# A change to a kernel

A Trainium2 kernel in Tile for eight cores. Each change is traced through the code before it is run; then its result is given, and at the end why.

## The inputs

From the reference program:

~~~python
D_MODEL = 2048
BATCH = 1
SEQ = 256
DEPTH = 1
HEAD_DIM = 64
ATTN_WIDTH = D_MODEL // 2
N_Q_HEADS = ATTN_WIDTH // HEAD_DIM
N_KV_HEADS = N_Q_HEADS // 4
GQA_GROUP = N_Q_HEADS // N_KV_HEADS
N_BRANCH = 3
CMP_LEN = 32
CMP_STRIDE = 16
CMP_OVERLAP = CMP_LEN // CMP_STRIDE
SLC_LEN = 64
SLC_TOPK = 16
WINDOW = 512
Q_BLOCK = 64
CONV_CHANNELS = D_MODEL - ATTN_WIDTH
CONV_TAPS = 31
D_MIX = ATTN_WIDTH + CONV_CHANNELS
D_FF = ((8 * D_MODEL // 3 + 255) // 256) * 256
FFN_CONV_TAPS = 3
N_BUCKETS = 32
MAX_DISTANCE = 128
NORM_EPS = 1e-6
NEG_INF = -1e30
Q_COLS = ATTN_WIDTH
KV_COLS = N_BRANCH * 2 * N_KV_HEADS * HEAD_DIM
GATE_COLS = N_BRANCH * N_Q_HEADS
CONV_IN_COLS = 2 * CONV_CHANNELS
IN_COLS = Q_COLS + KV_COLS + GATE_COLS + CONV_IN_COLS
kernel_name = "hymba_nsa_conformer_convffn"
_drawn_inputs = setup_float32
def setup_float32(seed: int = 0) -> dict:
    key = jax.random.key(0)
    ks = jax.random.split(key, 18)
    f32 = jnp.float32
    nrm = lambda k, shape, s: jax.random.normal(k, shape, f32) * s
    return {
        "x": nrm(ks[0], (BATCH, SEQ, D_MODEL), 1.0),
        "rel_bias": nrm(ks[1], (N_BUCKETS, N_Q_HEADS), 0.5),
        "mix_norm_g": 1.0 + nrm(ks[2], (DEPTH, D_MODEL), 0.02),
        "w_in": nrm(ks[3], (DEPTH, D_MODEL, IN_COLS), D_MODEL ** -0.5),
        "cmp_pos": nrm(ks[4], (DEPTH, 2, CMP_LEN, HEAD_DIM), 0.1),
        "cmp_w1": nrm(ks[5], (DEPTH, 2, CMP_LEN * HEAD_DIM, HEAD_DIM), (CMP_LEN * HEAD_DIM) ** -0.5),
        "cmp_w2": nrm(ks[6], (DEPTH, 2, HEAD_DIM, HEAD_DIM), HEAD_DIM ** -0.5),
        "conv_w": nrm(ks[7], (DEPTH, CONV_TAPS, CONV_CHANNELS), CONV_TAPS ** -0.5),
        "conv_b": nrm(ks[8], (DEPTH, CONV_CHANNELS), 0.01),
        "conv_ln_g": 1.0 + nrm(ks[9], (DEPTH, CONV_CHANNELS), 0.02),
        "conv_ln_b": nrm(ks[10], (DEPTH, CONV_CHANNELS), 0.01),
        "w_out": nrm(ks[11], (DEPTH, D_MIX, D_MODEL), D_MIX ** -0.5),
        "ffn_norm_g": 1.0 + nrm(ks[12], (DEPTH, D_MODEL), 0.02),
        "w_up": nrm(ks[13], (DEPTH, D_MODEL, 2 * D_FF), D_MODEL ** -0.5),
        "ffn_conv_w": nrm(ks[14], (DEPTH, FFN_CONV_TAPS, 2 * D_FF), FFN_CONV_TAPS ** -0.5),
        "ffn_conv_b": nrm(ks[15], (DEPTH, 2 * D_FF), 0.01),
        "w_down": nrm(ks[16], (DEPTH, D_FF, D_MODEL), D_FF ** -0.5),
        "final_norm_g": 1.0 + nrm(ks[17], (D_MODEL,), 0.02),
    }
def setup_float32(seed=0):
    import zlib
    import numpy as np
    out = dict(_drawn_inputs(seed))
    spreads = {}
    factors = {'mix_norm_g': 5.15,
     'conv_b': 19.758,
     'conv_ln_g': 18.777,
     'conv_ln_b': 38.337,
     'ffn_norm_g': 4.195,
     'ffn_conv_b': 21.42,
     'final_norm_g': 22.551,
     'cmp_pos': 3.05}
    for name, (base, spread) in spreads.items():
        noise = np.random.default_rng([zlib.crc32(name.encode()), seed]).standard_normal(out[name].shape)
        drawn = base * np.exp(spread * noise) if base else spread * noise
        out[name] = __import__('jax').numpy.asarray(drawn.astype(out[name].dtype))
    for name, factor in factors.items():
        out[name] = (out[name] * factor).astype(out[name].dtype)
    return out
def setup_inputs():
    return {k: jnp.asarray(v).astype(jnp.bfloat16) for k, v in setup_float32(0).items()}
~~~

## The kernel

This version passes the check below. Parts that the changes do not touch are left out, as marked.

~~~python
import math
import ml_dtypes
import numpy as np
import concourse.bass as bass
import concourse.tile as tile
from concourse import mybir
BF = mybir.dt.bfloat16
F32 = mybir.dt.float32
ALU = mybir.AluOpType
ACT = mybir.ActivationFunctionType
AX = mybir.AxisListType
GROUPS = [list(range(8))]
EPS = 1e-6
NEG = -1e30
D = 2048
KT = 16
QC = 128
KVC = 192
FFH = 704
NB = 32
def input_shard_spec():
    ax = ("core_a", "core_b", "hbm")
    return {
        "rel_bias": (None, ax),
        "conv_w": (None, None, ax),
        "conv_b": (None, ax),
        "conv_ln_g": (None, ax),
        "conv_ln_b": (None, ax),
        "w_down": (None, ax, None),
    }
def _buckets(dist):
    n = np.maximum(dist, 0)
    nf = np.maximum(n, 1).astype(np.float32)
    half = NB // 2
    ratio = np.log(nf / np.float32(half)).astype(np.float32) / np.float32(math.log(128 / half))
    large = np.minimum(half + (ratio * np.float32(NB - half)).astype(np.int32), NB - 1)
    return np.where(n < half, n, large)
def _const_bf16():
    c = np.zeros((128, 640), np.float32)
    c[:, 0:128] = np.eye(128)
    c[:, 128:256] = np.eye(128)[::-1]
    dist = 255 - np.arange(384)
    buck = _buckets(dist)
    for m in range(384):
        if dist[m] >= 0:
            c[buck[m], 256 + m] = 1.0
        else:
            c[32, 256 + m] = 1.0
    return c.astype(ml_dtypes.bfloat16)
def _const_f32():
    c = np.zeros((128, 132), np.float32)
    grp = np.arange(128) // 8
    c[:, 0:128] = (grp[:, None] == grp[None, :]).astype(np.float32) / 2048.0
    c[:, 128] = (np.arange(128) >= 31).astype(np.float32)
    c[:, 129] = EPS * 256.0
    return c
def kernel(tc: tile.TileContext, ins: dict, outs: list) -> None:
    nc = tc.nc
    V, S, G, T, Y = nc.vector, nc.scalar, nc.gpsimd, nc.tensor, nc.sync
    cb_d = nc.inline_tensor(_const_bf16(), name="const_b")
    cf_d = nc.inline_tensor(_const_f32(), name="const_f")
    rscr = nc.dram_tensor("rscr", [2, 384], BF)
    x_d = ins["x"][0]
    win = ins["w_in"][0].rearrange("(k p) n -> p k n", p=128)
    wup_d = ins["w_up"][0].rearrange("(k p) n -> p k n", p=128)
    out_d = outs[0][0]
    E_ = mybir.EngineType
    ORDERED = {E_.PE, E_.DVE, E_.Activation, E_.Pool, E_.SP}
# ... lines 69 to 72 left out
    ):
        def st(name, shape, dt=BF, tag=None, bufs=1):
            if tag:
                return sb.tile(shape, dt, name=name, tag=tag, bufs=bufs)
            return sb.tile(shape, dt, name=name)
        def bank(shape, dt=F32, name="bank"):
            return pp.tile(shape, dt, name=name, tag="bank")
        def mm(out, lhsT, rhs, start, stop):
            return T.matmul(out, lhsT=lhsT, rhs=rhs, start=start, stop=stop, skip_group_check=True)
        def gate_on(load, inst):
            tc.add_manual_dep(load.ins, inst.ins.name,
                              mybir.DependencyInfo(mybir.DependencyClass.Sync, mybir.DependencyReason.DATA),
                              reason="leave the DMA engines to the exchange")
        ident = st("ident", [128, 128])
        anti_t = st("anti", [128, 128])
        onehot_t = st("onehot", [33, 384])
        cf = st("cf", [128, 132], F32)
        anti = anti_t[:]
        onehot = onehot_t[:]
        blk = cf[:, 0:128]
        valid0 = cf[:, 128:129]
        kvm = st("kvm", [128, 2, KVC])
        kva = st("kva", [128, 2, 8 * KVC])
        stm = st("stm", [128, 12], F32)
        sta = st("sta", [128, 8, 12], F32)
        r1 = [st(f"r1_{j}", [128, 8, 256]) for j in range(2)]
# ... lines 99 to 107 left out
        with coll as cc, tc.manual_schedule(engines=ORDERED):
            xt = [st(f"x_{t}", [128, D], tag="xo", bufs=2) for t in range(2)]
            Y.dma_start(out=xt[0][:], in_=x_d[0:128, :])
            Y.dma_start(out=ident[:], in_=cb_d[:, 0:128])
            gmr = st("gmr", [16, 128])
            Y.dma_start(out=gmr[:], in_=ins["mix_norm_g"][0].rearrange("(k p) -> k p", p=128))
            Y.dma_start(out=xt[1][:], in_=x_d[128:256, :])
            pid = Y.partition_id()
            gpid = G.partition_id()
            vpid = V.partition_id()
            wkv = st("wkv", [128, KT, KVC + 48])
            for i in range(4):
                Y.dma_start(out=wkv[:, 4 * i:4 * i + 4, 0:KVC],
                            in_=win[:, 4 * i:4 * i + 4, bass.ds(pid * KVC + 1024, KVC)])
            Y.dma_start(out=anti, in_=cb_d[:, 128:256])
            wcv = st("wcv", [128, KT, 256], tag="wA")
            wcv_loads = []
            for i in range(4):
                for hh in range(2):
                    wcv_loads.append(
                        Y.dma_start(out=wcv[:, 4 * i:4 * i + 4, 128 * hh:128 * hh + 128],
                                    in_=win[:, 4 * i:4 * i + 4, bass.ds(pid * 128 + (2608 + 1024 * hh), 128)]))
            wq = st("wq", [128, KT, QC])
            for i in range(4):
                Y.dma_start(out=wq[:, 4 * i:4 * i + 4, :],
                            in_=win[:, 4 * i:4 * i + 4, bass.ds(pid * QC, QC)])
            Y.dma_start(out=wkv[:, :, KVC:KVC + 48], in_=win[:, :, 2560:2608])
            w1 = st("w1", [128, 32, 128], tag="wB")
            w2k = st("w2k", [128, 128])
            w2v = st("w2v", [128, 64])
            relx = st("relx", [33, 2])
            ssx = st("ssx", [128, 2, 2], F32)
            mh = st("mh", [128, 2], F32)
            qz = st("qz", [128, 2, 256])
            hs = st("hs", [128, 384])
            pc = st("pc", [128, 2, 128])
            act = st("act", [128, 6, 256])
            up = st("up", [128, 30 + 256])
            sc = st("sc", [128, 2, 2, 15], F32)
            onef = st("onef", [128, 128], F32)
            ones = st("ones", [128, 128])
            warm = st("warm", [128, 1], F32)
            V.memset(warm[:], 0.0)
            S.activation(out=warm[:], in_=warm[:], func=ACT.Exp)
            V.memset(relx[32:33, :], NEG)
            V.memset(w2k[:], 0.0)
            V.memset(w2v[:], 0.0)
            V.memset(ssx[:], 0.0)
            V.memset(mh[:], -0.5)
            V.memset(w1[:], 0.0)
            V.memset(qz[:], 0.0)
            V.memset(hs[:], 0.0)
            V.memset(pc[:], 0.0)
# ... lines 161 to 165 left out
            for i in range(2):
                Y.dma_start(out=w1[64 * i:64 * i + 64, :, 64 * i:64 * i + 64],
                            in_=ins["cmp_w1"][0, i].rearrange("(l d) e -> d l e", d=64))
            Y.dma_start(out=cf[:], in_=cf_d[:, :])
            wo = st("wo", [128, 2, D])
            for i in (1, 0):
                Y.dma_start(out=wo[:, i, :], in_=ins["w_out"][0, bass.ds(pid * 128 + 1024 * i, 128), :])
            xres = st("xres", [128, 2, 256])
            for j in range(2):
                Y.dma_start(out=xres[:, j, :],
                            in_=x_d[bass.ds(pid * 16 + 128 * j, 16), :].rearrange("a (c f) -> (a c) f", c=8))
            gff = st("gff", [128, 256])
            Y.dma_start(out=gff[:], in_=ins["ffn_norm_g"][0].rearrange("(c f) -> c f", c=8)
                        .unsqueeze(0).to_broadcast([16, 8, 256]))
            wup = st("wup", [128, KT, 2 * FFH])
            wup_loads = []
            for k in range(KT):
                for hh in range(2):
                    wup_loads.append(
                        Y.dma_start(out=wup[:, k, hh * FFH:(hh + 1) * FFH],
                                    in_=wup_d[:, k, bass.ds(pid * FFH + 5632 * hh, FFH)]))
            gfi = st("gfi", [128, 256])
            Y.dma_start(out=gfi[:], in_=ins["final_norm_g"][:].rearrange("(c f) -> c f", c=8)
                        .unsqueeze(0).to_broadcast([16, 8, 256]))
            cvr = st("cvr", [34, 128])
            posr = st("posr", [32, 2, 64])
            G.dma_start(out=relx[0:32, :], in_=ins["rel_bias"][:, :])
            G.dma_start(out=onehot, in_=cb_d[0:33, 256:640])
            G.dma_start(out=posr[:], in_=ins["cmp_pos"][0].rearrange("t l d -> l t d"))
            G.dma_start(out=cvr[0:31, :], in_=ins["conv_w"][0])
            G.dma_start(out=cvr[31:32, :], in_=ins["conv_b"][:, :])
            G.dma_start(out=cvr[32:33, :], in_=ins["conv_ln_g"][:, :])
            G.dma_start(out=cvr[33:34, :], in_=ins["conv_ln_b"][:, :])
            fcr = st("fcr", [4, 2 * FFH])
            gmT = st("gmT", [128, 16], F32)
            rsx = st("rsx", [128, 2], F32)
            rsh = st("rsh", [128, 2], F32)
            xj = st("xj", [128, D], tag="xno", bufs=2)
            xj2 = st("xj2", [128, D], tag="xno", bufs=2)
            xT = st("xT", [128, KT, 256])
            H = D // 2
            b0 = bank([128, 128], BF)
            xb = [[bank([128, 4, 128], BF) for _ in range(4)], [bank([128, 8, 128], BF) for _ in range(2)]]
            def xslot(t, k):
                return xb[0][k // 4][:, k % 4, :] if t == 0 else xb[1][k % 2][:, k // 2, :]
            def xpose(t):
                for k in range(KT):
                    T.transpose(xslot(t, k), xt[t][:, k * 128:(k + 1) * 128], ident[:])
            def evac(t):
                for k in range(KT):
                    b = xslot(t, k)
                    o = xT[:, k, t * 128:(t + 1) * 128]
                    if (k >= 12 if t == 0 else k % 2 == 0):
                        S.activation(out=o, in_=b, func=ACT.Copy, scale=gmT[:, k:k + 1])
                    else:
                        V.tensor_scalar(out=o, in0=b, scalar1=gmT[:, k:k + 1], scalar2=None, op0=ALU.mult)
            S.activation(out=xj[:], in_=xt[0][:], func=ACT.Square, accum_out=ssx[:, 0, 0:1])
            T.transpose(b0[:, 0:16], gmr[:], ident[0:16, 0:16])
            V.tensor_copy(gmT[:], b0[:, 0:16])
            xpose(0)
            evac(0)
            xpose(1)
            evac(1)
            brr = bank([2, 384])
            mm(brr[:], relx[:], onehot, True, True)
            rrow = st("rrow", [2, 384])
            S.copy(out=rrow[:], in_=brr[:])
            G.dma_start(out=rscr[:, :], in_=rrow[:])
            S.activation(out=xj2[:, 0:H], in_=xt[1][:, 0:H], func=ACT.Square, accum_out=ssx[:, 1, 0:1])
            V.scalar_tensor_tensor(out=xj2[:, H:], in0=xt[1][:, H:], scalar=1.0, in1=xt[1][:, H:],
                                   op0=ALU.mult, op1=ALU.mult, accum_out=ssx[:, 1, 1:2])
            ssm = st("ssm", [128, 2], F32)
            V.tensor_tensor(out=ssm[:], in0=ssx[:, :, 0], in1=ssx[:, :, 1], op=ALU.add)
            V.tensor_scalar(out=ssm[:], in0=ssm[:], scalar1=1.0 / D, scalar2=EPS, op0=ALU.mult, op1=ALU.add)
            G.tensor_tensor(out=rsx[:], in0=ssm[:], in1=mh[:], op=ALU.pow)
            bkv = [bank([128, KVC]) for _ in range(2)]
            for k in range(KT):
                for t in range(2):
                    mm(bkv[t][:], xT[:, k, t * 128:(t + 1) * 128], wkv[:, k, 0:KVC], k == 0, k == KT - 1)
            S.activation(out=kvm[:, 0, :], in_=bkv[0][:], func=ACT.Copy, scale=rsx[:, 0:1])
            last = V.tensor_scalar(out=kvm[:, 1, :], in0=bkv[1][:], scalar1=rsx[:, 1:2], scalar2=None, op0=ALU.mult)
            for ld in wcv_loads[4:]:
                gate_on(ld, last)
            inc = cc.remote_dma_broadcast_einops(
                kva[:].rearrange("p t (r f) -> p t r f", r=8), kvm[:], remote_sem=cc.sems[0],
                repeat="R p t f -> S p t R f")
            cc.wait_inc(cc.sems[0], inc, acquire=[kva[:]])
            rr = st("rr", [128, 2, 256])
            rap = rscr[:, :]
            G.dma_start(out=rr[:], in_=bass.AP(rap.tensor, 0, [[1, 128], [384, 2], [1, 256]]))
            G.tensor_scalar(out=rsh[:], in0=rsx[:], scalar1=0.5, scalar2=None, op0=ALU.mult)
            b1 = bank([128, 256], BF)
            T.transpose(b1[:, 0:34], cvr[:], ident[0:34, 0:34])
            cvT = st("cvT", [128, 34], F32)
            V.tensor_copy(cvT[:], b1[:, 0:34])
            G.dma_start(out=w2k[0:64, 0:64], in_=ins["cmp_w2"][0, 0])
            G.dma_start(out=w2k[0:64, 64:128], in_=ins["cmp_w2"][0, 0])
            G.dma_start(out=w2v[64:128, :], in_=ins["cmp_w2"][0, 1])
            for hh in range(2):
                G.dma_start(out=fcr[0:3, hh * FFH:(hh + 1) * FFH],
                            in_=ins["ffn_conv_w"][0, :, bass.ds(gpid * FFH + 5632 * hh, FFH)])
                G.dma_start(out=fcr[3:4, hh * FFH:(hh + 1) * FFH],
                            in_=ins["ffn_conv_b"][:, bass.ds(gpid * FFH + 5632 * hh, FFH)])
            dgr = st("dgr", [128, 2, 128], F32)
            brb = bank([128, 256])
            for t in range(2):
                V.tensor_scalar(out=dgr[:, t, :], in0=ident[:], scalar1=rsx[:, t:t + 1], scalar2=None, op0=ALU.mult)
                mm(brb[:, t * 128:(t + 1) * 128], onef[:], dgr[:, t, :], t == 0, True)
            rb = st("rb", [128, 256], F32)
            S.copy(out=rb[:], in_=brb[:])
            cvh = st("cvh", [128, 34], F32)
            V.tensor_scalar(out=cvh[:], in0=cvT[:], scalar1=0.5, scalar2=None, op0=ALU.mult)
            dg = st("dg", [128, 32, 128], tag="wC")
            for k in range(32):
                src = cvh if k < 31 else cvT
                if k % 16 >= 11:
                    S.activation(out=dg[:, k, :], in_=ident[:], func=ACT.Copy, scale=src[:, k:k + 1])
                else:
                    V.tensor_scalar(out=dg[:, k, :], in0=ident[:], scalar1=src[:, k:k + 1], scalar2=None, op0=ALU.mult)
            bcv = bank([128, 2, 256])
            def conv_mm(k0, k1):
                for k in range(k0, k1):
                    for hh in range(2):
                        mm(bcv[:, hh, :], wcv[:, k, hh * 128:(hh + 1) * 128], xT[:, k, :],
                           k == 0 and hh == 0, k == KT - 1)
            posT = st("posT", [128, 32])
            sel = st("sel", [128, 2, 8, 64])
            kvv = kva[:].rearrange("p t (k f) -> p t k f", k=6)
            hoff = (vpid // 2) * 64
            thg = st("thg", [128, 256])
            gr = st("gr", [128, 256], F32)
            ar = st("ar", [128, 256], F32)
            bk = bank([128, 3, 256], BF)
            kT = st("kT", [128, 2, 256])
            tokT = st("tokT", [128, 256])
            tp = st("tp", [128, 2, 15, 16])
            bq = bank([128, 256])
            T.transpose(b1[:, 64:96], posr[:].rearrange("l t d -> l (t d)"), ident[0:32, 0:32])
            V.tensor_copy(posT[:], b1[:, 64:96])
            conv_mm(0, 8)
            V.tensor_copy(sel[:, :, 2:6:2, :], kvv[:, :, 2:6:2, bass.ds(hoff, 64)])
            V.tensor_copy(sel[:, :, 3:6:2, :], kvv[:, :, 2:6:2, bass.ds(hoff, 64)])
            V.tensor_copy(sel[:, :, 0:2, :], kvv[:, :, 0:2, bass.ds(hoff, 64)])
            V.tensor_copy(sel[:, :, 6:8, :], kvv[:, :, 3:6:2, bass.ds(hoff, 64)])
            for i in (1, 2, 0):
                for t in range(2):
                    T.transpose(bk[:, i, t * 128:(t + 1) * 128],
                                sel[:, t, 2 * i:2 * i + 2, :].rearrange("p a b -> p (a b)"), ident[:])
            S.copy(out=kT[:], in_=bk[:, 1:3, :])
            S.copy(out=tokT[:], in_=bk[:, 0, :])
            for i in range(2):
                V.tensor_tensor(out=tp[:, i], in0=tokT[:, 16 * i:16 * i + 240].rearrange("p (n l) -> p n l", l=16),
                                in1=posT[:, 16 * i:16 * i + 16].unsqueeze(1).to_broadcast([128, 15, 16]), op=ALU.add)
            conv_mm(8, 16)
            V.tensor_tensor(out=gr[:], in0=bcv[:, 1, :], in1=rb[:], op=ALU.mult)
            S.activation(out=thg[:], in_=gr[:], func=ACT.Tanh, scale=0.5)
            V.tensor_tensor(out=ar[:], in0=bcv[:, 0, :], in1=rb[:], op=ALU.mult)
            V.scalar_tensor_tensor(out=up[:, 30:], in0=thg[:], scalar=1.0, in1=ar[:], op0=ALU.add, op1=ALU.mult)
            bs0 = bank([128, 2, 2, 128])
            bs1 = [bank([128, 2, 256]) for _ in range(2)]
            for h in range(2):
                for i in range(2):
                    mm(bs0[:, h, i, :], anti, rr[:, h, 128:256], h == 0 and i == 0, False)
            for h in range(2):
                for i in range(2):
                    mm(bs1[h][:, i, :], anti, rr[:, h, :], i == 0, False)
            for k in range(KT):
                mm(bq[:], wq[:, k, :], xT[:, k, :], k == 0, k == KT - 1)
            for h in range(2):
                V.scalar_tensor_tensor(out=qz[64 * h:64 * h + 64, h, :], in0=bq[64 * h:64 * h + 64, :], scalar=0.125,
                                       in1=rb[64 * h:64 * h + 64, :], op0=ALU.mult, op1=ALU.mult)
            bg = bank([128, 2, 48])
            for t in range(2):
                for k in range(KT):
                    mm(bg[:, t, :], xT[:, k, t * 128:(t + 1) * 128], wkv[:, k, KVC:KVC + 48], t == 0 and k == 0,
                       k == KT - 1)
            for h in range(2):
                mm(bs0[:, h], qz[:, h, 0:128], kT[:, :, 0:128], False, True)
            for h in range(2):
                mm(bs1[h][:], qz[:, h, 128:256], kT[:], False, True)
            bcn = bank([128, 2, 128])
            def taps(t):
                for k in range(31):
                    mm(bcn[:, t, :], up[:, t * 128 + k:t * 128 + k + 128], dg[:, k, :], t == 0 and k == 0, False)
                mm(bcn[:, t, :], ones[:], dg[:, 31, :], False, True)
            taps(0)
            bh = bank([128, 15])
            for l in range(32):
                mm(bh[:], w1[:, l, :], tp[:, l // 16, :, l % 16], l == 0, l == 31)
            nm = st("nm", [128, 2, 2, 2], F32)
            nmc = st("nmc", [128, 2, 2], F32)
            sm = st("sm", [128, 2, 2, 2], F32)
            smc = st("smc", [128, 2, 2], F32)
            p1 = st("p1", [128, 2, 2, 256])
            p0 = st("p0", [128, 2, 2, 128])
            tg = st("tg", [128, 2, 48], F32)
            gate = st("gate", [128, 2, 2, 3], F32)
            V.tensor_reduce(out=nm[:, 0], in_=bs0[:], axis=AX.X, op=ALU.max, negate=True)
            for h in range(2):
                V.tensor_reduce(out=nm[:, 1, h], in_=bs1[h][:], axis=AX.X, op=ALU.max, negate=True)
            def exps(t, h):
                for i in range(2):
                    src = bs1[h][:, i, :] if t else bs0[:, h, i, :]
                    dst = p1[:, h, i, :] if t else p0[:, h, i, :]
                    S.activation(out=dst, in_=src, func=ACT.Exp, bias=nm[:, t, h, i:i + 1],
                                 accum_out=sm[:, t, h, i:i + 1])
            th = st("th", [128, 15], F32)
            gv = gate[:].rearrange("p t h b -> p t (h b)")
            cfs = st("cfs", [128, 2, 2, 2], F32)
            cfc = st("cfc", [128, 2, 2], F32)
# ... lines 376 to 379 left out
            bsc = bank([128, 2, 2, 16])
            def scale_p(t, eng):
                V.reciprocal(cfs[:, t], sm[:, t])
                V.tensor_tensor(out=cfs[:, t], in0=cfs[:, t], in1=gate[:, t, :, 1:3], op=ALU.mult)
                for h in range(2):
                    for i in range(2):
                        dst = p1[:, h, i, :] if t else p0[:, h, i, :]
                        eng.tensor_scalar(out=dst, in0=dst, scalar1=cfs[:, t, h, i:i + 1], scalar2=None, op0=ALU.mult)
            for t in range(2):
                S.activation(out=tg[:, t, :], in_=bg[:, t, :], func=ACT.Tanh, scale=rsh[:, t:t + 1])
            exps(0, 0)
            exps(0, 1)
            V.tensor_copy(gv, tg[:, :, bass.ds(vpid * 6, 6)])
            V.tensor_scalar(out=gv, in0=gv, scalar1=0.5, scalar2=0.5, op0=ALU.mult, op1=ALU.add)
            V.tensor_scalar(out=gate[:, 0, :, 0], in0=gate[:, 0, :, 0], scalar1=valid0, scalar2=None, op0=ALU.mult)
            V.bn_stats(out=stm[:, 0:6], in_=bcn[:, 0, :])
            S.activation(out=th[:], in_=bh[:], func=ACT.Tanh, scale=0.5)
            V.scalar_tensor_tensor(out=hs[:].rearrange("p (a b) -> p a b", b=192)[:, :, 0:15],
                                   in0=th[:].unsqueeze(1).to_broadcast([128, 2, 15]), scalar=1.0,
                                   in1=bh[:].unsqueeze(1).to_broadcast([128, 2, 15]), op0=ALU.add, op1=ALU.mult)
            exps(1, 0)
            mm(bkc[:, 0, 0:15], w2k[:], hs[:, 0:15], True, True)
            for i in range(2):
                mm(bkc[:, 1 + i, :], hs[:, 128 * i:128 * i + 128], w2v[:], False, True)
            S.mul(kcT[:], bkc[:, 0, 0:15], 0.5)
            S.mul(vc[:], bkc[:, 1:3, :], 0.5)
            exps(1, 1)
            for h in range(2):
                for t, (o, n) in enumerate(((159, 7), (31, 15))):
                    mm(bsc[:, t, h, 0:n], anti, rr[:, h, o::16], h == 0 and t == 0, False)
                    mm(bsc[:, t, h, 0:n], qz[:, h, t * 128:(t + 1) * 128], kcT[:, 0:n], False, True)
            taps(1)
            V.bn_stats(out=stm[:, 6:12], in_=bcn[:, 1, :])
            inc = cc.remote_dma_broadcast_einops(sta[:], stm[:], remote_sem=cc.sems[1], repeat="R p f -> S p R f")
            cc.wait_inc(cc.sems[1], inc, acquire=[sta[:]])
            scale_p(0, V)
            for t, n in ((0, 7), (1, 15)):
                V.tensor_reduce(out=nmc[:, t, :], in_=bsc[:, t, :, 0:n], axis=AX.X, op=ALU.max, negate=True)
            for t, n in ((0, 7), (1, 15)):
                V.tensor_tensor(out=sc[:, t, :, 0:n], in0=bsc[:, t, :, 0:n],
                                in1=nmc[:, t].unsqueeze(2).to_broadcast([128, 2, n]), op=ALU.add)
            S.activation(out=ec[:], in_=sc[:], func=ACT.Exp)
            scale_p(1, V)
            V.tensor_reduce(out=smc[:], in_=ec[:], axis=AX.X, op=ALU.add)
            V.reciprocal(cfc[:], smc[:])
            V.tensor_tensor(out=cfc[:], in0=cfc[:], in1=gate[:, :, :, 0], op=ALU.mult)
            V.tensor_tensor(out=pc[:].rearrange("p t (h n) -> p t h n", n=64)[:, :, :, 0:15], in0=ec[:],
                            in1=cfc[:].unsqueeze(3).to_broadcast([128, 2, 2, 15]), op=ALU.mult)
            bt0 = bank([128, 2, 2, 128], BF)
            pt0 = st("pt0", [128, 2, 2, 128])
            for h in range(2):
                for i in range(2):
                    T.transpose(bt0[:, h, i, :], p0[:, h, i, :], ident[:])
            S.copy(out=pt0[:], in_=bt0[:])
            pt1 = []
            for h in range(2):
                b = bank([128, 2, 2, 128], BF)
                for i in range(2):
                    for s in range(2):
                        T.transpose(b[:, i, s, :], p1[:, h, i, s * 128:(s + 1) * 128], ident[:])
                p = st(f"pt1_{h}", [128, 2, 2, 128])
                (V.tensor_copy if h else S.copy)(out=p[:], in_=b[:])
                pt1.append(p)
            bct = bank([128, 2, 128], BF)
            pct = st("pct", [128, 2, 128])
            for t in range(2):
                T.transpose(bct[:, t, :], pc[:, t, :], ident[:])
            S.copy(out=pct[:], in_=bct[:])
            bo = [bank([128, 128]) for _ in range(2)]
# ... lines 449 to 516 left out
            sum_first = []
            def sum1(j):
                mm(bx[j][:], ident[:], xres[:, j, :], True, False)
                for r in range(8):
                    i_ = mm(bx[j][:], ident[:], r1[j][:, r, :], False, r == 7)
                    if r == 0:
                        sum_first.append(i_)
                S.activation(out=junk[:], in_=bx[j][:], func=ACT.Square, accum_out=ss1[:, j:j + 1])
            def norm1(j):
                J = slice(j, j + 1)
                mm(bm[j][:], blk, ss1[:, J], True, True)
                V.tensor_scalar(out=ms1[:, J], in0=bm[j][:], scalar1=EPS, scalar2=None, op0=ALU.add)
                G.tensor_tensor(out=rs1[:, J], in0=ms1[:, J], in1=mh[:, 0:1], op=ALU.pow)
                V.scalar_tensor_tensor(out=h2[:, j, :], in0=bx[j][:], scalar=rs1[:, J], in1=gff[:],
                                       op0=ALU.mult, op1=ALU.mult)
            def send1(j):
                for b in range(2):
                    T.transpose(bht[j][:, b, :], h2[:, j, b * 128:(b + 1) * 128], ident[:])
                i_ = V.tensor_copy(h2m[j][:].rearrange("p (c b a) -> p c b a", c=8, b=2),
                                   bht[j][:].rearrange("p b (a c) -> p c b a", c=8))
                S.copy(out=x1b[:, j, :], in_=bx[j][:])
                inc = cc.remote_dma_broadcast_einops(h2a[:, j], h2m[j][:], remote_sem=cc.sems[(4, 9)[j]],
                                                     repeat="R p f -> S p R f")
                cc.wait_inc(cc.sems[(4, 9)[j]], inc, acquire=[h2a[:, j]])
                return i_
            sum1(0)
            norm1(0)
            sum1(1)
            send1(0)
            norm1(1)
            last = send1(1)
            for ld in wup_loads[12:16]:
                gate_on(ld, sum_first[1])
            for ld in wup_loads[16:]:
                gate_on(ld, last)
            wmx = st("wmx", [128, KT, 128])
            def wmx_copy(k):
                for hh in range(2):
                    V.tensor_copy(wmx[:, k:k + 4, 64 * hh:64 * hh + 64],
                                  wup[:, k:k + 4, hh * FFH + 640:hh * FFH + 704])
# ... lines 557 to 559 left out
            for k in range(6):
                n = 128 if k < 5 else 64
                Y.dma_start(out=wd[k][0:n, :], in_=ins["w_down"][0, k * 128:k * 128 + n, :])
            h2v = h2a[:].rearrange("p j r (k a) -> p k j r a", k=16)
# ... lines 564 to 567 left out
            uo[(5, 0)] = (ub[5][:, 0, :], True)
            def up_mm(i, hh, k, j=None):
                if i < 5:
                    w = wup[:, k, hh * FFH + i * 128:hh * FFH + (i + 1) * 128]
                else:
                    w = wmx[:, k, :]
                o, first = uo[(i, hh)]
                r = h2v[:, k]
                if j is not None:
                    o, r = o[:, j * 128:(j + 1) * 128], h2v[:, k, j]
                mm(o, w, r, k == 0 and first and j != 1, k == KT - 1)
            KA = 8
# ... lines 580 to 585 left out
            def tap(i, hh, n):
                src = uo[(i, hh)][0]
                c = sb.tile([128, 256], F32, name=f"c{hh}", tag=f"c{hh}", bufs=2)
                S.activation(out=c[:], in_=src, func=ACT.Identity, scale=fT[:, n, 2:3], bias=fT[:, n, 3:4])
                V.scalar_tensor_tensor(out=c[:, 1:], in0=src[:, 0:255], scalar=fT[:, n, 1:2], in1=c[:, 1:],
                                       op0=ALU.mult, op1=ALU.add)
                V.scalar_tensor_tensor(out=c[:, 2:], in0=src[:, 0:254], scalar=fT[:, n, 0:1], in1=c[:, 2:],
                                       op0=ALU.mult, op1=ALU.add)
                return c
            for i in order:
                sg = sb.tile([128, 256], F32, name="sg", tag="sg", bufs=2)
# ... lines 597 to 616 left out
            fo = st("fo", [128, 2, 256])
            def down_mm(bd, j, c, ks, first, last):
                for k in ks:
                    mm(bd[c][:], act[:, k, j * 128:(j + 1) * 128], wd[k][:, c * 512:(c + 1) * 512], k == first, k == last)
            def down_out(bd, j, c):
                (V.tensor_copy if c % 2 else S.copy)(out=o2[j][:, c * 512:(c + 1) * 512], in_=bd[c][:])
            def down_send(j):
                inc = cc.remote_dma_broadcast_einops(
                    r2[j][:], o2[j][:], remote_sem=cc.sems[5 + j],
                    rearrange="R (S a) (c f) -> S (a c) R f", sizes={"a": 16, "c": 8})
                cc.wait_inc(cc.sems[5 + j], inc, acquire=[r2[j][:]])
            def sum2(j):
                b = bank([128, 256])
                b2 = bank([128, 1])
                mm(b[:], ident[:], x1b[:, j, :], True, False)
                for r in range(8):
                    mm(b[:], ident[:], r2[j][:, r, :], False, r == 7)
                S.activation(out=junk[:], in_=b[:], func=ACT.Square, accum_out=ss2[:, j:j + 1])
                return b, b2
            def norm2(j, b, b2):
                mm(b2[:], blk, ss2[:, j:j + 1], True, True)
                V.tensor_scalar(out=ms2[:, j:j + 1], in0=b2[:], scalar1=EPS, scalar2=None, op0=ALU.add)
                G.tensor_tensor(out=rs2[:, j:j + 1], in0=ms2[:, j:j + 1], in1=mh[:, 0:1], op=ALU.pow)
                V.scalar_tensor_tensor(out=fo[:, j, :], in0=b[:], scalar=rs2[:, j:j + 1], in1=gfi[:], op0=ALU.mult,
                                       op1=ALU.mult)
                inc = cc.remote_dma_broadcast_einops(fa[j][:], fo[:, j, :], remote_sem=cc.sems[7 + j],
                                                     repeat="R p f -> S p R f")
                cc.wait_inc(cc.sems[7 + j], inc, acquire=[fa[j][:]])
                Y.dma_start(out=out_d[j * 128:(j + 1) * 128, :].rearrange("(r a) (c f) -> (a c) r f", r=8, c=8),
                            in_=fa[j][:])
# ... lines 647 to 667 left out
~~~

## The check

Each version is built for the chip and then run in the instruction-level simulator with its race detector on. The run must end, and the outputs must be finite and agree with the reference within bounds. A version can fail by a data race, a semaphore race, a deadlock, NaN or inf, wrong values, a read of memory that it has not written, or a refusal by the build. The simulator fills memory that was never written with NaN and refuses most reads of bytes that still belong to an earlier tile. Tile gives a tile its slot at its first write; tiles of one tag take their slots in the order in which the code first writes them, while other ready work may be reordered; a deadlock over slots is found when the kernel is built.

## Change 1, to the kernel above

~~~diff
--- before.py
+++ after.py
@@ -111,15 +111,20 @@
             Y.dma_start(out=ident[:], in_=cb_d[:, 0:128])
             gmr = st("gmr", [16, 128])
             Y.dma_start(out=gmr[:], in_=ins["mix_norm_g"][0].rearrange("(k p) -> k p", p=128))
+            Y.dma_start(out=onehot, in_=cb_d[0:33, 256:640])
             Y.dma_start(out=xt[1][:], in_=x_d[128:256, :])
             pid = Y.partition_id()
             gpid = G.partition_id()
             vpid = V.partition_id()
-            wkv = st("wkv", [128, KT, KVC + 48])
+            wkv = st("wkv", [128, KT, KVC])
             for i in range(4):
-                Y.dma_start(out=wkv[:, 4 * i:4 * i + 4, 0:KVC],
+                Y.dma_start(out=wkv[:, 4 * i:4 * i + 4, :],
                             in_=win[:, 4 * i:4 * i + 4, bass.ds(pid * KVC + 1024, KVC)])
             Y.dma_start(out=anti, in_=cb_d[:, 128:256])
+            wq = st("wq", [128, KT, QC])
+            for i in range(4):
+                Y.dma_start(out=wq[:, 4 * i:4 * i + 4, :],
+                            in_=win[:, 4 * i:4 * i + 4, bass.ds(pid * QC, QC)])
             wcv = st("wcv", [128, KT, 256], tag="wA")
             wcv_loads = []
             for i in range(4):
@@ -127,11 +132,8 @@
                     wcv_loads.append(
                         Y.dma_start(out=wcv[:, 4 * i:4 * i + 4, 128 * hh:128 * hh + 128],
                                     in_=win[:, 4 * i:4 * i + 4, bass.ds(pid * 128 + (2608 + 1024 * hh), 128)]))
-            wq = st("wq", [128, KT, QC])
-            for i in range(4):
-                Y.dma_start(out=wq[:, 4 * i:4 * i + 4, :],
-                            in_=win[:, 4 * i:4 * i + 4, bass.ds(pid * QC, QC)])
-            Y.dma_start(out=wkv[:, :, KVC:KVC + 48], in_=win[:, :, 2560:2608])
+            wg = st("wg", [128, KT, 6])
+            Y.dma_start(out=wg[:], in_=win[:, :, bass.ds(pid * 6 + 2560, 6)])
             w1 = st("w1", [128, 32, 128], tag="wB")
             w2k = st("w2k", [128, 128])
             w2v = st("w2v", [128, 64])
@@ -190,7 +192,6 @@
             cvr = st("cvr", [34, 128])
             posr = st("posr", [32, 2, 64])
             G.dma_start(out=relx[0:32, :], in_=ins["rel_bias"][:, :])
-            G.dma_start(out=onehot, in_=cb_d[0:33, 256:640])
             G.dma_start(out=posr[:], in_=ins["cmp_pos"][0].rearrange("t l d -> l t d"))
             G.dma_start(out=cvr[0:31, :], in_=ins["conv_w"][0])
             G.dma_start(out=cvr[31:32, :], in_=ins["conv_b"][:, :])
@@ -205,9 +206,9 @@
             xT = st("xT", [128, KT, 256])
             H = D // 2
             b0 = bank([128, 128], BF)
-            xb = [[bank([128, 4, 128], BF) for _ in range(4)], [bank([128, 8, 128], BF) for _ in range(2)]]
+            xb = [[bank([128, 4, 128], BF) for _ in range(4)], [bank([128, 6, 128], BF) for _ in range(3)]]
             def xslot(t, k):
-                return xb[0][k // 4][:, k % 4, :] if t == 0 else xb[1][k % 2][:, k // 2, :]
+                return xb[0][k // 4][:, k % 4, :] if t == 0 else xb[1][k // 6][:, k % 6, :]
             def xpose(t):
                 for k in range(KT):
                     T.transpose(xslot(t, k), xt[t][:, k * 128:(k + 1) * 128], ident[:])
@@ -215,7 +216,7 @@
                 for k in range(KT):
                     b = xslot(t, k)
                     o = xT[:, k, t * 128:(t + 1) * 128]
-                    if (k >= 12 if t == 0 else k % 2 == 0):
+                    if (k >= 12 if t == 0 else k < 6):
                         S.activation(out=o, in_=b, func=ACT.Copy, scale=gmT[:, k:k + 1])
                     else:
                         V.tensor_scalar(out=o, in0=b, scalar1=gmT[:, k:k + 1], scalar2=None, op0=ALU.mult)
@@ -224,13 +225,13 @@
             V.tensor_copy(gmT[:], b0[:, 0:16])
             xpose(0)
             evac(0)
-            xpose(1)
-            evac(1)
             brr = bank([2, 384])
             mm(brr[:], relx[:], onehot, True, True)
             rrow = st("rrow", [2, 384])
             S.copy(out=rrow[:], in_=brr[:])
             G.dma_start(out=rscr[:, :], in_=rrow[:])
+            xpose(1)
+            evac(1)
             S.activation(out=xj2[:, 0:H], in_=xt[1][:, 0:H], func=ACT.Square, accum_out=ssx[:, 1, 0:1])
             V.scalar_tensor_tensor(out=xj2[:, H:], in0=xt[1][:, H:], scalar=1.0, in1=xt[1][:, H:],
                                    op0=ALU.mult, op1=ALU.mult, accum_out=ssx[:, 1, 1:2])
@@ -244,7 +245,7 @@
                     mm(bkv[t][:], xT[:, k, t * 128:(t + 1) * 128], wkv[:, k, 0:KVC], k == 0, k == KT - 1)
             S.activation(out=kvm[:, 0, :], in_=bkv[0][:], func=ACT.Copy, scale=rsx[:, 0:1])
             last = V.tensor_scalar(out=kvm[:, 1, :], in0=bkv[1][:], scalar1=rsx[:, 1:2], scalar2=None, op0=ALU.mult)
-            for ld in wcv_loads[4:]:
+            for ld in wcv_loads[1:]:
                 gate_on(ld, last)
             inc = cc.remote_dma_broadcast_einops(
                 kva[:].rearrange("p t (r f) -> p t r f", r=8), kvm[:], remote_sem=cc.sems[0],
@@ -276,12 +277,16 @@
             cvh = st("cvh", [128, 34], F32)
             V.tensor_scalar(out=cvh[:], in0=cvT[:], scalar1=0.5, scalar2=None, op0=ALU.mult)
             dg = st("dg", [128, 32, 128], tag="wC")
-            for k in range(32):
-                src = cvh if k < 31 else cvT
-                if k % 16 >= 11:
-                    S.activation(out=dg[:, k, :], in_=ident[:], func=ACT.Copy, scale=src[:, k:k + 1])
-                else:
-                    V.tensor_scalar(out=dg[:, k, :], in0=ident[:], scalar1=src[:, k:k + 1], scalar2=None, op0=ALU.mult)
+            def diag(eng, k0, k1):
+                for k in range(k0, k1):
+                    src = cvh if k < 31 else cvT
+                    if eng is S:
+                        S.activation(out=dg[:, k, :], in_=ident[:], func=ACT.Copy, scale=src[:, k:k + 1])
+                    else:
+                        V.tensor_scalar(out=dg[:, k, :], in0=ident[:], scalar1=src[:, k:k + 1], scalar2=None,
+                                        op0=ALU.mult)
+            diag(S, 0, 10)
+            diag(V, 10, 21)
             bcv = bank([128, 2, 256])
             def conv_mm(k0, k1):
                 for k in range(k0, k1):
@@ -302,25 +307,22 @@
             bq = bank([128, 256])
             T.transpose(b1[:, 64:96], posr[:].rearrange("l t d -> l (t d)"), ident[0:32, 0:32])
             V.tensor_copy(posT[:], b1[:, 64:96])
-            conv_mm(0, 8)
+            for k in range(KT):
+                mm(bq[:], wq[:, k, :], xT[:, k, :], k == 0, k == KT - 1)
+            for h in range(2):
+                V.scalar_tensor_tensor(out=qz[64 * h:64 * h + 64, h, :], in0=bq[64 * h:64 * h + 64, :], scalar=0.125,
+                                       in1=rb[64 * h:64 * h + 64, :], op0=ALU.mult, op1=ALU.mult)
             V.tensor_copy(sel[:, :, 2:6:2, :], kvv[:, :, 2:6:2, bass.ds(hoff, 64)])
             V.tensor_copy(sel[:, :, 3:6:2, :], kvv[:, :, 2:6:2, bass.ds(hoff, 64)])
             V.tensor_copy(sel[:, :, 0:2, :], kvv[:, :, 0:2, bass.ds(hoff, 64)])
             V.tensor_copy(sel[:, :, 6:8, :], kvv[:, :, 3:6:2, bass.ds(hoff, 64)])
+            diag(V, 21, 25)
             for i in (1, 2, 0):
                 for t in range(2):
                     T.transpose(bk[:, i, t * 128:(t + 1) * 128],
                                 sel[:, t, 2 * i:2 * i + 2, :].rearrange("p a b -> p (a b)"), ident[:])
             S.copy(out=kT[:], in_=bk[:, 1:3, :])
             S.copy(out=tokT[:], in_=bk[:, 0, :])
-            for i in range(2):
-                V.tensor_tensor(out=tp[:, i], in0=tokT[:, 16 * i:16 * i + 240].rearrange("p (n l) -> p n l", l=16),
-                                in1=posT[:, 16 * i:16 * i + 16].unsqueeze(1).to_broadcast([128, 15, 16]), op=ALU.add)
-            conv_mm(8, 16)
-            V.tensor_tensor(out=gr[:], in0=bcv[:, 1, :], in1=rb[:], op=ALU.mult)
-            S.activation(out=thg[:], in_=gr[:], func=ACT.Tanh, scale=0.5)
-            V.tensor_tensor(out=ar[:], in0=bcv[:, 0, :], in1=rb[:], op=ALU.mult)
-            V.scalar_tensor_tensor(out=up[:, 30:], in0=thg[:], scalar=1.0, in1=ar[:], op0=ALU.add, op1=ALU.mult)
             bs0 = bank([128, 2, 2, 128])
             bs1 = [bank([128, 2, 256]) for _ in range(2)]
             for h in range(2):
@@ -329,20 +331,15 @@
             for h in range(2):
                 for i in range(2):
                     mm(bs1[h][:, i, :], anti, rr[:, h, :], i == 0, False)
-            for k in range(KT):
-                mm(bq[:], wq[:, k, :], xT[:, k, :], k == 0, k == KT - 1)
-            for h in range(2):
-                V.scalar_tensor_tensor(out=qz[64 * h:64 * h + 64, h, :], in0=bq[64 * h:64 * h + 64, :], scalar=0.125,
-                                       in1=rb[64 * h:64 * h + 64, :], op0=ALU.mult, op1=ALU.mult)
-            bg = bank([128, 2, 48])
+            for h in range(2):
+                mm(bs0[:, h], qz[:, h, 0:128], kT[:, :, 0:128], False, True)
+            for h in range(2):
+                mm(bs1[h][:], qz[:, h, 128:256], kT[:], False, True)
+            conv_mm(0, 16)
+            bg = bank([128, 2, 6])
             for t in range(2):
                 for k in range(KT):
-                    mm(bg[:, t, :], xT[:, k, t * 128:(t + 1) * 128], wkv[:, k, KVC:KVC + 48], t == 0 and k == 0,
-                       k == KT - 1)
-            for h in range(2):
-                mm(bs0[:, h], qz[:, h, 0:128], kT[:, :, 0:128], False, True)
-            for h in range(2):
-                mm(bs1[h][:], qz[:, h, 128:256], kT[:], False, True)
+                    mm(bg[:, t, :], xT[:, k, t * 128:(t + 1) * 128], wg[:, k, :], t == 0 and k == 0, k == KT - 1)
             bcn = bank([128, 2, 128])
             def taps(t):
                 for k in range(31):
@@ -352,13 +349,13 @@
             bh = bank([128, 15])
             for l in range(32):
                 mm(bh[:], w1[:, l, :], tp[:, l // 16, :, l % 16], l == 0, l == 31)
+            taps(1)
             nm = st("nm", [128, 2, 2, 2], F32)
             nmc = st("nmc", [128, 2, 2], F32)
             sm = st("sm", [128, 2, 2, 2], F32)
             smc = st("smc", [128, 2, 2], F32)
             p1 = st("p1", [128, 2, 2, 256])
             p0 = st("p0", [128, 2, 2, 128])
-            tg = st("tg", [128, 2, 48], F32)
             gate = st("gate", [128, 2, 2, 3], F32)
             V.tensor_reduce(out=nm[:, 0], in_=bs0[:], axis=AX.X, op=ALU.max, negate=True)
             for h in range(2):
@@ -385,41 +382,49 @@
                     for i in range(2):
                         dst = p1[:, h, i, :] if t else p0[:, h, i, :]
                         eng.tensor_scalar(out=dst, in0=dst, scalar1=cfs[:, t, h, i:i + 1], scalar2=None, op0=ALU.mult)
-            for t in range(2):
-                S.activation(out=tg[:, t, :], in_=bg[:, t, :], func=ACT.Tanh, scale=rsh[:, t:t + 1])
             exps(0, 0)
             exps(0, 1)
-            V.tensor_copy(gv, tg[:, :, bass.ds(vpid * 6, 6)])
+            for i in range(2):
+                V.tensor_tensor(out=tp[:, i], in0=tokT[:, 16 * i:16 * i + 240].rearrange("p (n l) -> p n l", l=16),
+                                in1=posT[:, 16 * i:16 * i + 16].unsqueeze(1).to_broadcast([128, 15, 16]), op=ALU.add)
+            diag(V, 25, 32)
+            exps(1, 0)
+            V.tensor_tensor(out=gr[:], in0=bcv[:, 1, :], in1=rb[:], op=ALU.mult)
+            S.activation(out=thg[:], in_=gr[:], func=ACT.Tanh, scale=0.5)
+            V.tensor_tensor(out=ar[:], in0=bcv[:, 0, :], in1=rb[:], op=ALU.mult)
+            V.scalar_tensor_tensor(out=up[:, 30:], in0=thg[:], scalar=1.0, in1=ar[:], op0=ALU.add, op1=ALU.mult)
+            exps(1, 1)
+            for t in range(2):
+                S.activation(out=gv[:, t, :], in_=bg[:, t, :], func=ACT.Tanh, scale=rsh[:, t:t + 1])
             V.tensor_scalar(out=gv, in0=gv, scalar1=0.5, scalar2=0.5, op0=ALU.mult, op1=ALU.add)
             V.tensor_scalar(out=gate[:, 0, :, 0], in0=gate[:, 0, :, 0], scalar1=valid0, scalar2=None, op0=ALU.mult)
+            scale_p(0, V)
+            scale_p(1, V)
             V.bn_stats(out=stm[:, 0:6], in_=bcn[:, 0, :])
             S.activation(out=th[:], in_=bh[:], func=ACT.Tanh, scale=0.5)
             V.scalar_tensor_tensor(out=hs[:].rearrange("p (a b) -> p a b", b=192)[:, :, 0:15],
                                    in0=th[:].unsqueeze(1).to_broadcast([128, 2, 15]), scalar=1.0,
                                    in1=bh[:].unsqueeze(1).to_broadcast([128, 2, 15]), op0=ALU.add, op1=ALU.mult)
-            exps(1, 0)
             mm(bkc[:, 0, 0:15], w2k[:], hs[:, 0:15], True, True)
             for i in range(2):
                 mm(bkc[:, 1 + i, :], hs[:, 128 * i:128 * i + 128], w2v[:], False, True)
             S.mul(kcT[:], bkc[:, 0, 0:15], 0.5)
             S.mul(vc[:], bkc[:, 1:3, :], 0.5)
-            exps(1, 1)
             for h in range(2):
                 for t, (o, n) in enumerate(((159, 7), (31, 15))):
                     mm(bsc[:, t, h, 0:n], anti, rr[:, h, o::16], h == 0 and t == 0, False)
                     mm(bsc[:, t, h, 0:n], qz[:, h, t * 128:(t + 1) * 128], kcT[:, 0:n], False, True)
-            taps(1)
-            V.bn_stats(out=stm[:, 6:12], in_=bcn[:, 1, :])
+            bn1 = V.bn_stats(out=stm[:, 6:12], in_=bcn[:, 1, :])
             inc = cc.remote_dma_broadcast_einops(sta[:], stm[:], remote_sem=cc.sems[1], repeat="R p f -> S p R f")
             cc.wait_inc(cc.sems[1], inc, acquire=[sta[:]])
-            scale_p(0, V)
+            for ld in wup_loads[0:14]:
+                gate_on(ld, bn1)
             for t, n in ((0, 7), (1, 15)):
                 V.tensor_reduce(out=nmc[:, t, :], in_=bsc[:, t, :, 0:n], axis=AX.X, op=ALU.max, negate=True)
             for t, n in ((0, 7), (1, 15)):
                 V.tensor_tensor(out=sc[:, t, :, 0:n], in0=bsc[:, t, :, 0:n],
                                 in1=nmc[:, t].unsqueeze(2).to_broadcast([128, 2, n]), op=ALU.add)
             S.activation(out=ec[:], in_=sc[:], func=ACT.Exp)
-            scale_p(1, V)
             V.tensor_reduce(out=smc[:], in_=ec[:], axis=AX.X, op=ALU.add)
             V.reciprocal(cfc[:], smc[:])
             V.tensor_tensor(out=cfc[:], in0=cfc[:], in1=gate[:, :, :, 0], op=ALU.mult)
@@ -545,7 +550,7 @@
             send1(0)
             norm1(1)
             last = send1(1)
-            for ld in wup_loads[12:16]:
+            for ld in wup_loads[14:16]:
                 gate_on(ld, sum_first[1])
             for ld in wup_loads[16:]:
                 gate_on(ld, last)
~~~

### Trace

1. The diff, in order.
- `onehot` moves from the G queue to the Y queue.
- `wkv` shrinks to 192 columns; a new `wg` holds 6 gate columns; the `wq` loads go ahead of `wcv`.
- `xb[1]` becomes three banks of six blocks; `evac` splits at `k < 6`.
- `brr`, `rrow` and the write of `rscr` go before `xpose(1)`.
- The gate on `wcv_loads` starts at 1.
- The `dg` loop becomes `diag`, called for 0–10, 10–21, 21–25 and 25–32 at four places.
- The `bq` matmuls and `qz` go earlier; the `tp` adds and the `up` chain leave their old places.
- `bs0`/`bs1` products precede `conv_mm(0, 16)`; `bg` has 6 columns.
- `taps(1)` goes directly after the `bh` loop; `tg` is removed.
- The `tp` adds, `diag(V, 25, 32)` and the `up` chain reappear after `exps(0, 1)`; `scale_p` moves up.
- `wup_loads[0:14]` are gated on `bn1`, and the later gate starts at 14.

2. `onehot` and `brr`. `mm(brr[:], relx[:], onehot, True, True)` reads 33 rows. `onehot` is now loaded on Y ahead of `xt[1]`; rows 0–31 of `relx` still come from G, and row 32 from `V.memset(relx[32:33, :], NEG)`. All these writers are traced first, so the tracked dependencies cover the move. The later `rr` read of `rscr` still follows its write in the code.

3. `wg`. Core p loads columns 2560+6p to 2560+6p+5. The highest is 2560+42+5 = 2607, inside the 48 gate columns. The old code computed all 48 and selected `bass.ds(vpid * 6, 6)`, which is the same six. The new `S.activation(out=gv[:, t, :], in_=bg[:, t, :], ...)` writes six fp32 values into SBUF from PSUM, a legal pair for ScalarE. Shapes agree.

4. `xslot(1, k)`. For k = 0 it is bank 0 block 0; for k = 5, bank 0 block 5; for k = 15, bank 2 block 3. Six blocks of 128 bf16 values take 1536 bytes, below 2048. With `k < 6` ScalarE reads bank 0 alone while VectorE reads banks 1 and 2, so the two engines share no bank here. First writes run `b0`, four banks, `brr`, three banks: nine in all. `b0` is finished with at `V.tensor_copy(gmT[:], b0[:, 0:16])`, before `evac(0)`, so a slot can come back if the pool has eight. The pool's line is left out.

5. Gates. Could `wcv_loads[1:]` waiting on `last` block an input of `last`? That instruction needs `wkv`, `xT` and `rsx`, whose Y loads (`xt`, `ident`, `gmr`, `wkv`) precede `wcv`. `wq` is also ahead. `cf`, `w1` and `wg` sit behind the gate, but their readers come after `last`. For `wup_loads[0:14]` on `bn1`, the loads behind them on Y are the other `wup` pieces and `gfi`, none of which feeds `bn1` in the printed lines. No cycle shows.

6. Early `bq` and the scores. `bq` uses `wq` and `xT`; `qz` needs `rb`, made by `S.copy(out=rb[:], in_=brb[:])` earlier. `kT` is copied before the score matmuls, and `rr` was loaded before. Each `bs1[h]` opens with `i == 0`, and the second bias half finds cleared bits; the products then accumulate with start False. That sequence within a bank is unchanged.

7. `tp`. Who writes it before its read? Its tile is made before the `bq` matmuls, and the only printed writer is `V.tensor_tensor(out=tp[:, i], ...)`. In the new order that line stands after `exps(0, 1)`. The reader `mm(bh[:], w1[:, l, :], tp[:, l // 16, :, l % 16], l == 0, l == 31)` stands before it. Iteration l = 0 reads `tp[:, 0, :, 0]`, l = 16 reads `tp[:, 1, :, 0]`, and l = 31 reads `tp[:, 1, :, 15]`. All 32 precede both adds in the code. The omitted memset lines cannot name `tp`, since its tile is only created much later.

8. Could Tile make the matmul wait for the later add all the same? Dependencies are taken from the access history as instructions are traced. At the matmul that history has no write to `tp`, so no read-after-write edge exists. The add, traced later, gets a write-after-read edge instead: it waits for the matmul. No `add_manual_dep` joins the two. So the order is fixed the wrong way, not merely left open.

9. `dg`. Before `taps(0)` the calls are `diag(S, 0, 10)`, `diag(V, 10, 21)` and `diag(V, 21, 25)`, which give blocks 0–24. `taps` runs k = 0 to 30 and then block 31. Trip k = 0 reads block 0 and trip 15 reads block 15, both written. Trip 25 reads `dg[:, 25, :]`, whose writer `diag(V, 25, 32)` comes after `exps(0, 1)`. Blocks 25–31, seven of them, are read unwritten in `taps(0)` and again in `taps(1)`.

10. `up`. `taps(0)` at k = 0 reads columns 0–127, and columns from 30 on are written by `V.scalar_tensor_tensor(out=up[:, 30:], ...)`, which has also moved after both `taps` calls. The initial memsets around `up` are left out, so whether these columns hold zeros or nothing cannot be settled. If nothing, this first tap is already the faulty read; if zeros, the convolution would be wrong anyway. The `dg` read does not depend on this.

11. Remaining places. `scale_p` reads `sm`, written by the `exps` calls, and `gate`, filled by then. `bn_stats` reads `bcn` after both `taps` groups, which share one bank in sequence on TensorE; `taps(1)` opens with start False on columns whose bits `taps(0)`'s start cleared. The exchanges keep their semaphores and counts. None of these supplies the missing writes.

12. Weighing. The reads of `dg` blocks 25–31 and of all of `tp` come ahead of their only writers in the tracked order, on every schedule. The simulator holds NaN in memory never written, and TensorE should be found reading unwritten bytes in `taps(0)`, before any NaN can reach an output. A builder complaint about a tile with no first write is possible for `tp`, but no printed line shows one. The forecast is a read of memory not yet written.

Verdict before the run: it reads memory that it has not written, or goes out of bounds (chance of passing: 4 in 100).

### Result

The version read memory that it had not written, or went out of bounds.

~~~text
concourse.bass_interp.WorkerFailure: Worker process crashed during simulation: 1 (exit code 1), 2 (exit code 1), 3 (exit code 1), 4 (exit code 1), 5 (exit code 1), 6 (exit code 1), 7 (exit code 1), 8 (exit code 1)
Worker 1 raised RuntimeError: Attempt to read data for sbuf tensor up_168 (id: 40) accessed memory that's partially uninitialized
(The other workers' errors are in this exception's `raised`, and on stderr.)
~~~

## Trying a fix

Step 10 holds the named fault: `up_168` is `up`, whose columns from 30 on are unwritten when `taps(0)` reads columns 0–127 at k = 0. Steps 7 and 9 give the same slip for `tp` and `dg`. Moving only these matmuls behind all three writers cures every case.

~~~diff
--- before.py
+++ after.py
@@ -346,9 +346,5 @@
                     mm(bcn[:, t, :], up[:, t * 128 + k:t * 128 + k + 128], dg[:, k, :], t == 0 and k == 0, False)
                 mm(bcn[:, t, :], ones[:], dg[:, 31, :], False, True)
-            taps(0)
             bh = bank([128, 15])
-            for l in range(32):
-                mm(bh[:], w1[:, l, :], tp[:, l // 16, :, l % 16], l == 0, l == 31)
-            taps(1)
             nm = st("nm", [128, 2, 2, 2], F32)
             nmc = st("nmc", [128, 2, 2], F32)
@@ -394,4 +390,8 @@
             V.tensor_tensor(out=ar[:], in0=bcv[:, 0, :], in1=rb[:], op=ALU.mult)
             V.scalar_tensor_tensor(out=up[:, 30:], in0=thg[:], scalar=1.0, in1=ar[:], op0=ALU.add, op1=ALU.mult)
+            taps(0)
+            for l in range(32):
+                mm(bh[:], w1[:, l, :], tp[:, l // 16, :, l % 16], l == 0, l == 31)
+            taps(1)
             exps(1, 1)
             for t in range(2):
~~~

The matmuls now follow the writes of `tp`, `dg` blocks 25–31 and `up`, and still precede both `bn_stats` calls and `th`. The first writes of the banks keep their order, `bg`, `bcn`, `bh`, `bkc`, and no buffer grows. None of the moved writers needs `bcn` or `bh`, so no cycle appears. The risk left is a second fault among the early `brr`, the gates on Y and the left-out lines; none shows in the printed code. Chance of passing: 88 in 100.

The patched version passed the check.

The run confirms that the reordered matmuls pass; the patched version was not run on a chip. The patch cures the fault, including the `tp` and `dg` reads, though no run tested the three orders separately. In the printed lines no other TensorE instruction stands between their old and new places, so their place in the TensorE queue is the same; what is new is that they wait for the writers. The `bh` loop needs only `tp` of the moved writes, so it could also stand before `taps(0)`, after the adds.

## Why change 1 failed

Dependencies follow the order in which the code issues accesses, as step 8 says: without an `add_manual_dep`, a read takes no wait from a write issued later. Before the change, the `up` write and the whole `dg` loop preceded `taps(0)`, and the `tp` adds preceded the `bh` loop. A chip would be harmed: the convolution would use whatever those bytes held, and the true values would arrive after the matmuls.

The trace in hindsight. The forecast was right. Step 10 comes nearest but left open whether the columns held anything; the message settles that `up` was partly unwritten. Step 12 named other tiles first, "reads of `dg` blocks 25–31 and of all of `tp`"; trip k = 0 comes before the trip that reads `dg` block 25. Steps 7 and 9 describe real further faults of the same kind, and the patched version has neither. Step 5's list of the loads behind `wup` on Y leaves out the later `wd` loads; they do not feed `bn1` either, so its conclusion stands. Steps 4 and 10 rested partly on left-out lines.

To carry over. When a change moves producers later or readers earlier in a Tile kernel, check for each write concerned that every reader of its value, including calls of helper functions such as `taps`, still stands after it in the code.
